# A change to a kernel

A Trainium2 kernel in Tile. Each change is traced through the code before it is run; then its result is given, and at the end why.

## The inputs

From the reference program:

~~~python
D_MODEL = 1024
BATCH = 1
SEQ = 1024
DEPTH = 1
DEC_BATCH = 8
DEC_SEQ = 8
PAST_LEN = 512
PAGE_SIZE = 128
N_BRANCH = 4
MIX_W = D_MODEL // 4
SB_HEADS = 4
SB_HD = MIX_W // SB_HEADS
SB_BLOCK = 128
SB_BIAS_INIT = -7.0
CONV_W = 3
RW_HD = 64
RW_HEADS = MIX_W // RW_HD
RW_DECAY_LORA = 32
RW_A_LORA = 32
RW_G_LORA = 64
RW_COLS = 3 * MIX_W + RW_DECAY_LORA + RW_A_LORA + RW_G_LORA
RW_GN_EPS = 64e-5
CHUNK = 128
SGU_GROUPS = 4
SGU_GD = MIX_W // SGU_GROUPS
N_MEM = 256
X_HEADS = 4
X_HD = D_MODEL // X_HEADS
D_FF = 4 * D_MODEL
ALPHA = (2 * DEPTH) ** 0.25
BETA = (8 * DEPTH) ** -0.25
LN_EPS = 1e-5
OFF_B = 3 * MIX_W
OFF_C = 6 * MIX_W
OFF_D = OFF_C + RW_COLS
IN_COLS = OFF_D + 2 * MIX_W
kernel_name = 'stickbreak_conv_rwkv7_sgu_hybrid_step'
~~~

The reference program's inputs, by name, type and shape:

~~~text
x_prompt: float32 [1, 1024, 1024]
x_sample: float32 [8, 8, 1024]
mem_prompt: float32 [1, 256, 1024]
cache_k: float32 [1, 40, 128, 4, 64]
cache_v: float32 [1, 40, 128, 4, 64]
page_table: int32 [8, 4]
cache_mem_k: float32 [1, 8, 256, 4, 256]
cache_mem_v: float32 [1, 8, 256, 4, 256]
state_conv: float32 [1, 8, 2, 256]
state_wkv: float32 [1, 8, 4, 64, 64]
state_shift: float32 [1, 8, 896]
w_in: float32 [1, 1024, 2944]
sb_bias: float32 [1, 4]
w_gate: float32 [1, 1024, 4096]
b_gate: float32 [1, 4096]
w_branch: float32 [1, 4, 256, 1024]
w_o: float32 [1, 1024, 1024]
conv_w: float32 [1, 3, 256]
rw_mu: float32 [1, 896]
rw_w0: float32 [1, 256]
rw_w2: float32 [1, 32, 256]
rw_a0: float32 [1, 256]
rw_a2: float32 [1, 32, 256]
rw_g2: float32 [1, 64, 256]
rw_kk: float32 [1, 256]
rw_ka: float32 [1, 256]
rw_rk: float32 [1, 4, 64]
rw_gn_g: float32 [1, 256]
rw_gn_b: float32 [1, 256]
sgu_ln_g: float32 [1, 256]
sgu_ln_b: float32 [1, 256]
sgu_ws: float32 [1, 4, 128, 128]
sgu_b: float32 [1, 4, 128]
w_mq: float32 [1, 1024, 1024]
w_mk: float32 [1, 1024, 1024]
w_mv: float32 [1, 1024, 1024]
w_mo: float32 [1, 1024, 1024]
w_up: float32 [1, 1024, 4096]
w_down: float32 [1, 4096, 1024]
ln1_g: float32 [1, 1024]
ln1_b: float32 [1, 1024]
ln2_g: float32 [1, 1024]
ln2_b: float32 [1, 1024]
ln3_g: float32 [1, 1024]
ln3_b: float32 [1, 1024]
~~~

## The kernel

This version passes the check below. Parts that the changes do not touch are left out, as marked.

~~~python
from contextlib import ExitStack
import numpy as np
import concourse.bass as bass
import concourse.tile as tile
from concourse import mybir
F32 = mybir.dt.float32
F32R = mybir.dt.float32r
I32 = mybir.dt.int32
AF = mybir.ActivationFunctionType
ALU = mybir.AluOpType
AX = mybir.AxisListType
PSUM = bass.MemoryType.PSUM
DRAM = bass.MemoryType.DRAM
T = 1088
NP = 1024
CH = ((0, 384), (384, 384), (768, 320))
DEC = float(np.exp(-0.5))
ALPHA = float(2.0 ** 0.25)
C_BG, C_CONV, C_MU, C_W0, C_A0, C_KK, C_KA, C_RK, C_GNG, C_GNB, C_SB = 0, 32, 38, 45, 47, 49, 51, 53, 55, 57, 59
NVEC = 63
CTEMPS = 7
HR = (slice(0, 64), slice(64, 128))
def sv(a, x):
    return a.rearrange("p (s x) -> p s x", x=x)
class Kern:
    def __init__(self, ctx, tc, I, O, dbg=None):
        self.ctx, self.tc, self.nc, self.I, self.O, self.dbg = ctx, tc, tc.nc, I, O, dbg
        self.wk2 = False
    def pool(self, name, bufs=1, **kw):
        if kw.get("space") is not DRAM:
            kw["reuse_waits"] = "tile"
        return self.tc.tile_pool(name=name, bufs=bufs, **kw)
    def g(self, name, shape=None, pool=None, dtype=F32):
        return (pool or self.gp).tile(shape or [128, 1152], dtype, name=name, tag="g")
# ... lines 35 to 37 left out
    def wk_ps(self, name="wk", tag="wk"):
        return self.psw.tile([128, 512], F32, name=name, tag=tag, bufs=2 if tag == "wk" and self.wk2 else None)
    def act_tables(self, after):
        ld = self.nc.scalar.preload_act_table_set("natural_log_exp_and_others")
        self.tc.add_manual_dep(ld.ins, after.ins.name, mybir.DependencyInfo(mybir.DependencyClass.NoSync, mybir.DependencyReason.DATA),
                               reason="the functions before it are in another set")
        return ld
    def split_w(self, src, eng=None, pool=None):
        nc = self.nc
        ph, pl = pool or (self.whi, self.wlo)
        raw = self.wraw.tile([128, 1024], F32, name="wraw", tag="raw")
# ... lines 49 to 54 left out
    def gemm_b(self, ps, n, w, x, kts=8, first=True, last=True):
# ... lines 56 to 62 left out
    def gemm_a(self, ps, n, t, act, w, kts=8):
# ... lines 64 to 84 left out
    def run(self):
        tc, nc, I, O = self.tc, self.nc, self.I, self.O
        ctx = self.ctx
        const = ctx.enter_context(self.pool("const"))
        self.dr = ctx.enter_context(self.pool("scratch", space=DRAM))
        self.wraw = ctx.enter_context(self.pool("wraw", 2))
# ... lines 91 to 94 left out
        self.sm = s_w.enter_context(self.pool("small", 2))
        self.lo_eng = nc.gpsimd
        ident = self.ident = const.tile([128, 128], F32, name="ident")
        vec = self.vec = const.tile([128, NVEC], F32, name="vec")
        eps = self.eps = const.tile([128, 4], F32, name="eps")
# ... lines 100 to 104 left out
        nc.sync.dma_start(vec, I["vec"])
        nc.sync.dma_start(ident, I["ident"])
        nc.vector.memset(eps[:, 0:1], 1e-5)
        nc.vector.memset(eps[:, 1:2], 64e-5)
        nc.vector.memset(eps[:, 2:3], 1.0)
        self.hC = self.dr.tile([128, 7, 1097], F32, name="hC")
        self.hD = self.dr.tile([128, 9, 512], F32, name="hD")
# ... lines 112 to 117 stand in the diff
        self.db = s_db.enter_context(self.pool("db", 3))
        s_c = ExitStack()
        self.tp = s_c.enter_context(self.pool("ctemps", 1, side="right"))
        cc = s_c.enter_context(self.pool("cC", side="right"))
        self.psw = s_c.enter_context(self.pool("psc", 1, space=PSUM))
        self.psa = s_c.enter_context(self.pool("psa", 1, space=PSUM))
        self.wk2 = True
        self.h_c(cc)
# ... lines 126 to 146 stand in the diff
        self.pw = s_pw.enter_context(self.pool("pw", 3))
        self.psw = s_m.enter_context(self.pool("psg", 3, space=PSUM))
        self.lo_eng = nc.vector
        mix = self.gates()
        s_x.close()
        s_pw.close()
        s_act = ExitStack()
# ... lines 154 to 158 left out
        self.psw = ctx.enter_context(self.pool("psw2", 4, space=PSUM))
# ... lines 160 to 162 left out
        nc, I = self.nc, self.I
# ... lines 164 to 171 left out
    def h_tile(self, src, chunks=(0, 1, 2), w=None):
# ... lines 173 to 179 left out
    def h_a(self):
        nc, I, O = self.nc, self.I, self.O
# ... lines 182 to 193 left out
        st = [self.g("stv", [128, 9, 128], self.db) for _ in range(2)]
# ... lines 195 to 205 left out
        for pr in range(2):
            nc.gpsimd.dma_start(self.vA[pr], st[pr].rearrange("p a b -> p (a b)"))
            nc.gpsimd.dma_start(O["v"][pr], st[pr].rearrange("p a b -> p (a b)"))
    def sb_chunk(self, ps, w, bias, carry, mask):
        nc = self.nc
        z, e, s = (self.ab.tile([128, 512], F32, name=x, tag=x) for x in ("z", "e", "s"))
        nc.scalar.activation(z[:, :w], ps, AF.Identity, bias=bias)
        nc.vector.tensor_scalar(e[:, :w], z[:, :w], 40.0, None, op0=ALU.min)
        nc.scalar.activation(e[:, :w], e[:, :w], AF.Exp)
        nc.scalar.activation(e[:, :w], e[:, :w], AF.Ln, bias=self.eps[:, 2:3])
        nc.vector.tensor_max(e[:, :w], z[:, :w], e[:, :w])
        if mask:
            mo, mw, m, neg = mask
            nc.vector.tensor_mul(e[:, mo:mo + mw], e[:, mo:mo + mw], m)
        rev = e[:, :w][:, ::-1]
        nc.vector.tensor_tensor_scan(s[:, :w][:, ::-1], rev, rev, carry if carry is not None else 0.0, op0=ALU.add, op1=ALU.max)
        nc.gpsimd.tensor_sub(z[:, :w], z[:, :w], s[:, :w])
        if mask:
# ... lines 224 to 334 stand in the diff
            col = lambda j: self.vec[:, C_CONV + 2 * j + pr:C_CONV + 2 * j + pr + 1]
            zp = self.g("zp", pool=db)
            smp = zp[:, 1026:1106].rearrange("p (s x) -> p s x", x=10)
            nc.vector.memset(zp[:, 0:2], 0.0)
            stc = self.sm.tile([128, 16], F32, name="stc", tag="stc")
# ... lines 340 to 366 left out
    def h_d(self):
        nc, I = self.nc, self.I
        for half in range(2):
            w = [self.split_w(I["w_d"][half * 2 + j]) for j in range(2)]
            wd = lambda kt: tuple(a[:, (kt % 4) * 256:(kt % 4) * 256 + 256] for a in w[kt // 4])
            for t0 in (0, 4, 8):
                st = self.g("stD", [128, 4, 256], self.db)
                nt = min(4, 9 - t0)
                for t in range(t0, t0 + nt):
                    ps = self.mm_ps()
                    self.gemm_a(ps, 256, t, self.xact, wd)
                    d = st[:, t - t0, :]
                    if t < 8:
                        nc.scalar.copy(d, ps[:, :256])
                    else:
                        nc.scalar.copy(d[0:64], ps[64:128, :256])
                        nc.vector.tensor_add(d[0:64], d[0:64], ps[0:64, :256])
# ... lines 384 to 390 stand in the diff
        nc.sync.dma_start(sb, I["sgu_b"])
        ws = dp.tile([128, 4, 128], F32, name="ws")
        nc.sync.dma_start(ws.rearrange("p a b -> p (a b)"), I["sgu_ws"])
        w8 = dp.tile([64, 4, 64], F32, name="ws8")
        nc.sync.dma_start(w8.rearrange("p a b -> p (a b)"), I["sgu_ws8"])
        tm = dp.tile([128, 192], F32, name="tmask")
# ... lines 397 to 438 stand in the diff
        for i in range(ng):
            nc.vector.bn_stats(st[:P, i, :], d[:, i * 512:min(n, i * 512 + 512)])
# ... lines 441 to 448 stand in the diff
    def ct(self, name, tag="t"):
        return self.tp.tile([128, 2, 264], F32, name=name, tag=tag, bufs=CTEMPS if tag == "t" else 4)
    def cf(self, name, n, tag="t"):
        return self.ct(name, tag).rearrange("p r n -> p (r n)")[:, :2 * n].rearrange("p (r n) -> p r n", n=n)
    def h_c(self, cc):
        nc, I, O = self.nc, self.I, self.O
# ... lines 455 to 457 left out
        st, w = {}, {}
# ... lines 459 to 462 left out
        def part(m, chunks):
            smp = sv(st[m][:, 1025:1097], 9)
# ... lines 465 to 473 left out
        order = (6, 2, 3, 0, 1, 4, 5)
# ... lines 475 to 489 left out
    def branch_c(self, cc):
        nc, I, O = self.nc, self.I, self.O
        vec = self.vec
        self.cc = cc
# ... lines 494 to 498 left out
        for t, x in ((cm, "cmask"), (self.lw, "lora"), (self.smask, "smask"), (self.te, "teye")):
            nc.sync.dma_start(t, I[x])
        nc.vector.tensor_scalar(self.omu, vec[:, C_MU:C_MU + 7], -1.0, 1.0, op0=ALU.mult, op1=ALU.add)
# ... lines 502 to 525 stand in the diff
        n, x, o, w = (64, 8, 1025, 72) if smp else (256, 64, 256 * c, 257)
        ns = n // x
        V = lambda q, pr: vec[:, q + pr:q + pr + 1]
        flat = lambda a: a.rearrange("p r n -> p (r n)")
        by = lambda a: a.rearrange("p r (s x) -> p (r s) x", x=x)
        d = {"c": c, "n": n, "x": x, "ns": ns}
# ... lines 532 to 552 left out
        sg, a = self.cf("sg", n), self.cf("aa", n)
        for rows, dst, b in ((slice(0, 32), sg, C_W0), (slice(32, 64), a, C_A0)):
            ps = self.wk_ps("lo")
            for pr in range(2):
                nc.tensor.matmul(ps[:, pr * 256:pr * 256 + n], self.lw[rows, 128 * pr:128 * pr + 128], tl[rows, :n], start=True, stop=True)
            for pr in range(2):
                last = nc.scalar.activation(dst[:, pr], ps[:, pr * 256:pr * 256 + n], AF.Sigmoid, bias=V(b, pr))
        self.act_tables(last)
# ... lines 561 to 569 stand in the diff
            nc.scalar.mul(kk[:, pr], k[:, pr], V(C_KK, pr))
        nc.scalar.activation(rn, kk, AF.Square)
        ps = headsum(rn)
        nc.vector.tensor_scalar(rn, ps, 1e-24, None, op0=ALU.max)
        nc.scalar.activation(rn, rn, AF.Ln)
        nc.scalar.activation(rn, rn, AF.Exp, scale=-0.5)
        nc.vector.tensor_mul(kk, kk, rn)
        at, bh, kh, v = (self.cf(q, n, "v") for q in ("at", "bh", "kh", "v"))
        rt = flat(cc.tile([128, 2, 256], F32, name="rt", tag="rt", bufs=2))[:, :2 * n].rearrange("p (r n) -> p r n", n=n)
        nc.vector.scalar_tensor_tensor(by(at), by(kk), -1.0, Pp[:, :, 0:x], op0=ALU.mult, op1=ALU.mult)
        nc.gpsimd.tensor_mul(bh, kk, a)
        nc.vector.tensor_mul(bh, bh, Pi)
        for pr in range(2):
            nc.vector.tensor_scalar(a[:, pr], a[:, pr], 1.0, V(C_KA, pr), op0=ALU.subtract, op1=ALU.mult)
        nc.vector.scalar_tensor_tensor(k, a, 1.0, k, op0=ALU.add, op1=ALU.mult)
# ... lines 585 to 592 stand in the diff
        nc.sync.dma_start(raw[:, :, :w], self.hC[:, 4:6, o:o + w])
        for i in range(2):
            mu, om = vec[:, C_MU + 4 + i:C_MU + 5 + i], self.omu[:, 4 + i:5 + i]
            if smp:
                cur, prev, out = sv(raw[:, i, 0:72], 9)[:, :, 1:9], sv(raw[:, i, 0:72], 9)[:, :, 0:8], sv(v[:, i], 8)
# ... lines 598 to 601 left out
        ps = headsum(r)
# ... lines 603 to 605 left out
        d.update(at=at, bh=bh, kh=kh, v=v, rt=rt)
        return d
    def c_blocks(self, d):
        nc, cm, cc = self.nc, self.cm, self.cc
        smp = d["c"] == 4
        nblk, nb = (1, 64) if smp else (2, 128)
        at, bh, kh, rt, v = (d[q] for q in ("at", "bh", "kh", "rt", "v"))
        tok = d["tok"] = cc.tile([128, 4, 4, 128], F32, name="tok", tag="tok", bufs=2)
        Mrb = d["Mrb"] = cc.tile([128, 4, 2, 128], F32, name="Mrb", tag="Mrb", bufs=2)
        U = d["U"] = cc.tile([128, 2, 2, 2, 64], F32, name="U", tag="U", bufs=2)
        Y = d["Y"] = cc.tile([128, 2, 256], F32, name="Y", tag="Y", bufs=2)
# ... lines 617 to 621 left out
        for pr in range(2):
# ... lines 623 to 645 left out
    def c_solve(self, d):
        nc, cc, c = self.nc, self.cc, d["c"]
        L = d["L"]
        Ld = self.dr.tile([4, 8, 32, 32], F32, name="Ld", tag=f"Ld{c}")
        Li = cc.tile([128, 32, 32], F32, name="Li", tag="Li")
        Ti = cc.tile([128, 8, 32], F32, name="Ti", tag="Ti")
        tp = cc.tile([128, 8, 32], F32, name="tpr", tag="tpr")
        for q in range(4):
            nc.sync.dma_start(Ld[q].rearrange("i s t -> s i t"), L[32 * q:32 * q + 32, :, :, 32 * q:32 * q + 32].rearrange("s b h t -> s (b h) t"))
        for e in range(4):
            nc.sync.dma_start(Li[32 * e:32 * e + 32], Ld.rearrange("q i s t -> (q i) s t"))
        if c < 4:
            Lf = L.rearrange("p b h t -> p (b h) t")
            nc.gpsimd.tensor_mul(Lf, Lf, self.cm[:, None, 384:512].to_broadcast([128, 8, 128]))
        nc.gpsimd.tensor_copy(Ti, self.te)
        nc.gpsimd.memset(Li.rearrange("p a b -> p (a b)")[:, 0::33], 1.0)
        tf = tp.rearrange("p a s -> p (a s)")
        for t in range(1, 32):
            h = t // 4 + 1
            tv = tf[:, :h * (t + 1)].rearrange("p (a s) -> p a s", s=t + 1)
            nc.vector.tensor_mul(tv, Ti[:, 0:h, 0:t + 1], Li[:, 0:t + 1, t:t + 1].rearrange("p s o -> p o s").to_broadcast([128, h, t + 1]))
            nc.vector.tensor_reduce(Ti[:, 0:h, t:t + 1], tv, axis=AX.X, op=ALU.add)
        Td = self.dr.tile([4, 8, 8, 4, 32], F32, name="Td", tag=f"Td{c}")
        for e in range(4):
            nc.sync.dma_start(Td[:, :, :, e, :].rearrange("q i l t -> (q i) l t"), Ti[32 * e:32 * e + 32])
        TT = d["TT"] = cc.tile([128, 8, 128], F32, name="TT", tag="TT")
        nc.gpsimd.memset(TT, 0.0)
        for q in range(4):
            nc.sync.dma_start(TT[32 * q:32 * q + 32, :, 32 * q:32 * q + 32], Td[q].rearrange("i l e t -> (l e) i t"))
    def c_uw(self, d):
        nc, cc = self.nc, self.cc
        smp = d["c"] == 4
        nblk, nb = (1, 64) if smp else (2, 128)
        TT, U, L = d["TT"], d["U"], d["L"]
        WT = d["WT"] = cc.tile([128, 2, 256], F32, name="WT", tag="WT")
# ... lines 681 to 696 left out
        for pr, b, pb, atok in work:
# ... lines 698 to 701 left out
            for hh in range(2):
                nc.tensor.matmul(ps[HR[hh], 128:128 + nb], atok[:, HR[hh]], TT[:nb, 2 * pb + hh, :nb], start=True, stop=True)
            nc.scalar.copy(U[:nb, b, :, pr, :], ps[:nb, 0:128].rearrange("p (h i) -> p h i", h=2))
            nc.scalar.copy(WT[:, pr, cs], ps[:, 128:128 + nb])
    def c_chain(self, d, S):
        nc, cc = self.nc, self.cc
        pairs = [(pr, hh) for pr in range(2) for hh in range(2)]
# ... lines 709 to 714 stand in the diff
            st = self.psa.tile([128, 2, 512], F32, name="st", tag="st")
            yps, sn = st[:, 0, 128:256], st[:, 1, 128:256]
            for pr, hh in pairs:
                nc.tensor.matmul(st[q, hh, cols(pr)], WT[HR[hh], pr, ts], S[HR[hh], pr, :], start=True, stop=True)
            nc.vector.tensor_add(two(SA)[q], st[q, :, 0:128], two(U[:, b])[q])
            tmp = cc.tile([128, 2, 64], F32, name="tmpS", tag="tmpS", bufs=2)
# ... lines 721 to 727 left out
            S2 = cc.tile([128, 2, 64], F32, name="S", tag="S", bufs=2)
# ... lines 729 to 733 left out
            S = S2
        return S
    def c_sample(self, d):
        nc, I, O, cm, cc = self.nc, self.I, self.O, self.cm, self.cc
        tok, Mrb, U, WT, rt, Y, pc = (d[q] for q in ("tok", "Mrb", "U", "WT", "rt", "Y", "pc"))
        for pr in range(2):
# ... lines 740 to 766 left out
    def c_norm(self, d):
        nc, vec, cc, n = self.nc, self.vec, self.cc, d["n"]
        V = lambda q, pr: vec[:, q + pr:q + pr + 1]
        c0 = NP if d["c"] == 4 else 256 * d["c"]
        Y = d["Y"][:, :, :n]
        q, bo = (cc.tile([128, 2, 256], F32, name=x, tag=x)[:, :, :n] for x in ("gnq", "bor"))
        nc.sync.dma_start(bo, self.bonus[:, :, c0:c0 + n])
        ps = self.wk_ps("gn")
        pv = ps[:, :2 * n].rearrange("p (r n) -> p r n", n=n)
        nc.tensor.matmul(pv, self.bones, Y, start=True, stop=True)
        nc.vector.scalar_tensor_tensor(Y, pv, -1.0 / 64, Y, op0=ALU.mult, op1=ALU.add)
        nc.scalar.activation(q, Y, AF.Square)
        ps = self.wk_ps("gn")
        pv = ps[:, :2 * n].rearrange("p (r n) -> p r n", n=n)
        nc.tensor.matmul(pv, self.bones, q, start=True, stop=True)
        nc.scalar.activation(q, pv, AF.Ln, bias=self.eps[:, 1:2], scale=1.0 / 64)
        nc.scalar.activation(q, q, AF.Exp, scale=-0.5)
        nc.vector.tensor_mul(Y, Y, q)
        for pr in range(2):
            nc.scalar.activation(Y[:, pr], Y[:, pr], AF.Identity, scale=V(C_GNG, pr), bias=V(C_GNB, pr))
        nc.gpsimd.tensor_add(Y, Y, bo)
        ps = self.wk_ps("gt")
        for pr in range(2):
# ... lines 790 to 796 stand in the diff
            raw = self.wraw.tile([128, 1024], F32, name="mraw", tag="raw")
            nc.sync.dma_start(raw, I["memT"][j])
            h = mp.tile([128, 4, 256], F32R, name=f"memh{j}")
            l = mp.tile([128, 4, 256], F32R, name=f"meml{j}")
            rv = raw.rearrange("p (k n) -> p k n", n=256)
            nc.scalar.copy(h, rv)
            nc.vector.tensor_sub(l, rv, h.bitcast(F32))
            mh.append(h)
            ml.append(l)
        x = lambda kt: (mh[kt // 4][:, kt % 4, :], ml[kt // 4][:, kt % 4, :])
        for m in range(8):
# ... lines 808 to 815 stand in the diff
                ps = self.mm_ps()
                tk = slice(t * 128, t * 128 + 128)
                steps = []
                for kt in range(8):
                    wh, wl = (a[:, (kt % 4) * 256:(kt % 4) * 256 + 256] for a in w[kt // 4])
                    xh, xl = x(kt)
# ... lines 822 to 829 stand in the diff
        order = (3, 1, 2, 0)
        def load(i):
            bh = [self.g("bhi", pool=mp, dtype=F32R) for _ in range(2)]
            bl = [self.g("blo", pool=mp, dtype=F32R) for _ in range(2)]
            for c, (c0, n) in enumerate(CH):
# ... lines 835 to 841 left out
        nxt = load(order[0])
        for gi, i in enumerate(order):
            bh, bl, pw = nxt
            for m in range(8):
                ms = slice(m * 128, m * 128 + 128)
                hi, lo = self.split_w(I["w_gate"][8 * i + m])
                if m == 4 and gi < 3:
                    nxt = load(order[gi + 1])
                for c, (c0, n) in enumerate(CH):
# ... lines 851 to 857 left out
                    sg = mp.tile([128, 384], F32, name="sg", tag="sg", bufs=3)
# ... lines 859 to 866 left out
        return self.split_w(src, pool=(self.pw, self.pw))
# ... lines 868 to 884 left out
        gb = [self.g("lng", [128, 1024]), self.g("lnb", [128, 1024])]
# ... lines 886 to 926 left out
    def softmax(self, ps, name="pT"):
        nc, sm = self.nc, self.sm
        v = ps.rearrange("p (h k) -> p h k", k=256)
        mx = sm.tile([128, 2], F32, name="mx", tag="mx")
        nc.vector.tensor_reduce(mx, v, axis=AX.X, op=ALU.max)
# ... lines 932 to 946 left out
    def rest(self, act):
        nc, I, O, ctx = self.nc, self.I, self.O, self.ctx
        self.whi = ctx.enter_context(self.pool("whi2", 4))
        self.wlo = ctx.enter_context(self.pool("wlo2", 4))
        self.sm = ctx.enter_context(self.pool("small2", 2))
        self.gp = ctx.enter_context(self.pool("g3", 11))
        rows = lambda d: (lambda t: d[t * 128:min(T, t * 128 + 128)])
# ... lines 954 to 961 stand in the diff
            nc.gpsimd.dma_start(self.x1d[t][:P], y[t][:P])
        x1 = self.to_act(y)
        q = [self.g("q") for _ in range(8)]
        at = self.new_act()
        sT = self.wk_ps("ssT")
# ... lines 967 to 976 left out
        def sample_weights():
            st = self.sm.tile([128, 512], F32, name="sT", tag="p")
# ... lines 979 to 1068 left out
        gb = [self.g("lng", [128, 1024]), self.g("lnb", [128, 1024])]
        for i in range(2):
            nc.sync.dma_start(gb[i], I["ln"][4 + i])
        for t in range(9):
            P = 128 if t < 8 else 64
# ... lines 1074 to 1078 left out
def _consts():
# ... lines 1080 to 1089 left out
    cm[:64, 512:576] = (c8 & (s < t))[:64, :64]
    cm[:64, 576:640] = (c8 & (s <= t))[:64, :64]
    cm[:64, 640:648] = np.arange(64)[:, None] // 8 == np.arange(8)[None]
# ... lines 1093 to 1105 stand in the diff
    sm = np.concatenate([np.arange(512) % 64 != 0, np.arange(128) % 8 != 0]).astype(f)
    return {"cmask": cm, "amask": am, "tmask": tm, "smask": np.tile(sm, (128, 1)), "teye": te.reshape(128, 8, 32), "ident": np.eye(128, dtype=f)}
def _prep(a):
    x = np.concatenate([a["x_prompt"][0], a["x_sample"].reshape(64, 1024)])
    xT = x.T.reshape(8, 128, T).transpose(1, 0, 2)
# ... lines 1111 to 1125 left out
    d["w_mv"] = quarter(a["w_mv"][0])
    d["w_up"] = _ktiles(a["w_up"][0], 128).reshape(32, 128, 1024)
    d["w_down"] = a["w_down"][0].reshape(32, 128, 1024)
# ... lines 1129 to 1136 stand in the diff
    cols = lambda v: v.reshape(-1, 128).T
    rep = lambda v: np.tile(v.reshape(1, -1), (128, 1))
    d["vec"] = np.concatenate([cols(a["b_gate"][0]), cols(a["conv_w"][0]), cols(a["rw_mu"][0]), cols(a["rw_w0"][0]),
                               cols(a["rw_a0"][0]), cols(a["rw_kk"][0]), cols(a["rw_ka"][0]), cols(a["rw_rk"][0]),
                               cols(a["rw_gn_g"][0]), cols(a["rw_gn_b"][0]), rep(a["sb_bias"][0])], 1)
    d["ln"] = np.stack([rep(a[k][0]) for k in ("ln1_g", "ln1_b", "ln2_g", "ln2_b", "ln3_g", "ln3_b")])
    d["sgu_ln"] = np.concatenate([rep(a["sgu_ln_g"][0]), rep(a["sgu_ln_b"][0])], 1)
    ws = a["sgu_ws"][0]
    d["sgu_ws"] = ws.transpose(2, 0, 1).reshape(128, 512)
    w8 = np.zeros((8, 8, 4, 8, 8), ws.dtype)
# ... lines 1147 to 1150 left out
    sb = np.zeros((128, 8), b.dtype)
    sb[:, 0:4] = b
    sb[:64, 4:8] = np.tile(b[:8], (8, 1))
# ... lines 1154 to 1161 left out
def _post(o):
    kT = o["kT"].reshape(256, T).T
    v = o["v"].reshape(2, 128, 9, 128).transpose(2, 1, 0, 3).reshape(1152, 256)
    mk = o["mkT"].transpose(1, 0, 2).reshape(1024, 256).T
    mv = o["mv"].transpose(1, 0, 2).reshape(256, 1024)
# ... lines 1167 to 1178 left out
    return tuple(np.ascontiguousarray(x) for x in out)
# ... lines 1180 to 1193 left out
~~~

## The check

Each version is built for the chip and then run in the instruction-level simulator with its race detector on. The run must end, and the outputs must be finite and agree with the reference within bounds. A version can fail by a data race, a semaphore race, a deadlock, NaN or inf, wrong values, a read of memory that it has not written, or a refusal by the build. The simulator fills memory that was never written with NaN and refuses most reads of bytes that still belong to an earlier tile. Tile gives a tile its slot at its first write; tiles of one tag take their slots in the order in which the code first writes them, while other ready work may be reordered; a deadlock over slots is found when the kernel is built. The race detector takes semaphore waits and drains, with what follows from them, as order. Queue order serves between TensorE's matmuls and transposes, except in the row-tile case below; on another engine it does not order a compute instruction's write after an earlier compute instruction's read, whatever the distance. It also counts as data races, when nothing orders them, two engines on one PSUM bank and 32-partition quadrant, reads included; two matmuls from different row tiles of one tiling mode into one bank and quadrant; and two Pool instructions in which different Q7 cores both read or both write the same 16 partitions, the cores being counted from each operand's start partition. A wait on an engine's compute instruction covers its earlier compute instructions. Most reads of SBUF or PSUM bytes last written under another tensor's name are refused, padding included.

## Change 1, to the kernel above

~~~diff
--- before.py
+++ after.py
@@ -112,6 +112,7 @@
         self.qk = self.dr.tile([4, 128, T], F32, name="qk")
         self.vA = self.dr.tile([2, 128, 1152], F32, name="vA")
         self.br = [self.dr.tile([2, 128, T], F32, name=f"br{i}") for i in range(4)]
+        self.mkv = self.dr.tile([2, 128, 2048], F32, name="mkv")
         self.bonus = self.dr.tile([128, 2, T], F32, name="bonus")
         self.x1d = self.dr.tile([9, 128, 1024], F32, name="x1d")
         s_db = ExitStack()
@@ -126,21 +127,21 @@
         self.branch_c(cc)
         self.wk2 = False
         s_c.close()
+        self.h_d()
         self.h_a()
-        self.h_d()
-        s_d = ExitStack()
-        self.psw = s_d.enter_context(self.pool("psdd", 2, space=PSUM))
-        self.branch_d(s_d.enter_context(self.pool("dD", side="right")))
-        s_d.close()
+        self.branch_b()
+        s_db.close()
         s_a = ExitStack()
         self.gp = s_a.enter_context(self.pool("gA", 6, side="right"))
-        self.ab = s_a.enter_context(self.pool("aslots", 4, side="right"))
+        self.ab = s_a.enter_context(self.pool("aslots", 3, side="right"))
         ca = s_a.enter_context(self.pool("cA", side="right"))
         self.psw = s_a.enter_context(self.pool("psA", 1, space=PSUM))
-        self.branch_a(ca)
+        with self.pool("dD", side="right") as dp:
+            self.branch_d(dp)
+            self.branch_a(ca)
+        with self.pool("memx") as mp:
+            self.mem_kv(mp)
         s_a.close()
-        self.branch_b()
-        s_db.close()
         s_m = ExitStack()
         self.mp = s_m.enter_context(self.pool("mixp", 16))
         s_pw = ExitStack()
@@ -224,111 +225,114 @@
             nc.gpsimd.tensor_add(z[:, mo:mo + mw], z[:, mo:mo + mw], neg)
         nc.scalar.activation(z[:, :w], z[:, :w], AF.Exp)
         return z, s
-    def transpose_sb(self, src, n):
+    def transpose_sb(self, blocks):
         nc = self.nc
         dst = self.ab.tile([128, 4, 128], F32, name="wT", tag="wT")
-        nb = (n + 127) // 128
-        rows = min(n, 128)
+        nb, rows = len(blocks), blocks[0].shape[-1]
         ps = self.psw.tile([128, 512], F32, name="wtp", tag="wtp", bufs=2)
-        for j in range(nb):
-            nc.tensor.transpose(ps[:rows, j * 128:j * 128 + 128], src[:, j * 128:j * 128 + rows], self.ident)
+        for j, b in enumerate(blocks):
+            nc.tensor.transpose(ps[:rows, j * 128:j * 128 + 128], b, self.ident)
         nc.vector.tensor_copy(dst[:rows, :nb, :], ps[:rows, :nb * 128].rearrange("p (j q) -> p j q", q=128))
         return dst
     def branch_a(self, ca):
         nc, I = self.nc, self.I
-        am = ca.tile([128, 385], F32, name="am")
+        am = ca.tile([128, 387], F32, name="am")
         nc.sync.dma_start(am, I["amask"])
-        pt = ca.tile([128, 32], I32, name="pt")
+        pt = ca.tile([128, 40], I32, name="pt")
         nc.sync.dma_start(pt, I["page_table"])
-        ptf = ca.tile([128, 32], F32, name="ptf")
+        ptf = ca.tile([128, 40], F32, name="ptf")
         nc.vector.tensor_copy(ptf, pt)
-        nc.vector.tensor_scalar(ptf, ptf, 128.0, am[:, 384:385], op0=ALU.mult, op1=ALU.add)
-        rows = ca.tile([128, 32], I32, name="rows")
+        nc.vector.tensor_scalar(ptf[:, 0:32], ptf[:, 0:32], 128.0, am[:, 384:385], op0=ALU.mult, op1=ALU.add)
+        nc.vector.tensor_scalar(ptf[:, 32:40], ptf[:, 32:40], 32.0, am[:, 385:386], op0=ALU.mult, op1=ALU.add)
+        rows = ca.tile([128, 40], I32, name="rows")
         nc.vector.tensor_copy(rows, ptf)
-        own = []
+        pairs, own = [], []
         for pr in range(2):
             qT, kT, v = self.g("qT"), self.g("kT"), self.g("v", [128, 9, 128])
             nc.sync.dma_start(qT[:, :T], self.qk[pr])
             nc.sync.dma_start(kT[:, :T], self.qk[2 + pr])
             nc.sync.dma_start(v.rearrange("p a b -> p (a b)"), self.vA[pr])
             nc.gpsimd.tensor_scalar(qT[:, :T], qT[:, :T], 0.125, None, op0=ALU.mult)
-            nc.scalar.preload_act_table_set("natural_log_exp_and_others")
-            for i in range(8):
-                n = (i + 1) * 128
-                yps = self.wk_ps("yps", "y")
-                carry = [None, None]
-                for o in range(i // 4 * 512, -1, -512):
-                    w = min(512, n - o)
-                    zps = [self.psw.tile([128, 512], F32, name="z", tag="z", bufs=3) for _ in range(2)]
-                    for hh in range(2):
-                        R = slice(64 * hh, 64 * hh + 64)
-                        nc.tensor.matmul(zps[hh][:, :w], qT[R, i * 128:i * 128 + 128], kT[R, o:o + w], start=True, stop=True)
-                    for hh in range(2):
-                        R = slice(64 * hh, 64 * hh + 64)
-                        wt, S = self.sb_chunk(zps[hh][:, :w], w, self.vec[:, C_SB + 2 * pr + hh:C_SB + 2 * pr + hh + 1], carry[hh],
-                                              (i * 128 - o, 128, am[:, 0:128], am[:, 128:256]) if carry[hh] is None else None)
-                        carry[hh] = S[:, 0:1]
-                        wT = self.transpose_sb(wt, w)
-                        for j in range(w // 128):
-                            nc.tensor.matmul(yps[R, 0:128], v[:, o // 128 + j, R], wT[:, j, :], start=o == i // 4 * 512 and j == 0,
-                                             stop=o == 0 and j == w // 128 - 1)
-                yo = self.ab.tile([128, 128], F32, name="yo", tag="yo")
-                nc.scalar.copy(yo, yps[:, 0:128])
-                nc.gpsimd.dma_start(self.br[0][pr][:, i * 128:i * 128 + 128], yo)
-            qx = ca.tile([128, 1152], F32, name=f"qx{pr}")
-            nc.gpsimd.memset(qx, 0.0)
-            qo = ca.tile([128, 128], F32, name=f"qo{pr}")
-            nc.gpsimd.memset(qo, 0.0)
+            pairs.append((qT, kT, v))
+            qb = ca.tile([128, 8, 2, 8], F32, name=f"qb{pr}")
+            nc.gpsimd.memset(qb, 0.0)
             for hh in range(2):
-                R = slice(64 * hh, 64 * hh + 64)
-                nc.vector.tensor_copy(qx[R, 64 * hh:64 * hh + 1088].rearrange("p (s x) -> p s x", x=136)[:, :, 0:8],
-                                      qT[R, NP:T].rearrange("p (s q) -> p s q", q=8))
-                nc.vector.tensor_copy(qo[R, 64 * hh:64 * hh + 64], qT[R, NP:T])
+                nc.vector.tensor_copy(qb[HR[hh], :, hh, :], sv(qT[HR[hh], NP:T], 8))
             kv = ca.tile([128, 192], F32, name=f"kv{pr}")
             nc.vector.tensor_copy(kv[:, 0:64], kT[:, NP:T])
             nc.vector.tensor_copy(kv[0:64, 64:192], v[0:64, 8, :])
-            own.append((qx, qo, kv))
-        self.sample_a(own, am, rows)
-    def sample_a(self, own, am, rows):
+            own.append((qb.rearrange("p s h q -> p (s h q)"), kv))
+        self.sample_a(own, am, rows, ca)
+        for pr in range(2):
+            qT, kT, v = pairs[pr]
+            for i4 in range(2):
+                yo = self.ab.tile([128, 4, 128], F32, name="yo", tag="yo", bufs=1)
+                for i in range(4 * i4, 4 * i4 + 4):
+                    n = (i + 1) * 128
+                    yps = self.wk_ps("yps", "y")
+                    carry = [None, None]
+                    for o in range(i // 4 * 512, -1, -512):
+                        w = min(512, n - o)
+                        zps = [self.psw.tile([128, 512], F32, name="z", tag="z", bufs=2) for _ in range(2)]
+                        for hh in range(2):
+                            nc.tensor.matmul(zps[hh][:, :w], qT[HR[hh], i * 128:i * 128 + 128], kT[HR[hh], o:o + w], start=True, stop=True)
+                        for hh in range(2):
+                            wt, S = self.sb_chunk(zps[hh][:, :w], w, self.vec[:, C_SB + 2 * pr + hh:C_SB + 2 * pr + hh + 1], carry[hh],
+                                                  (i * 128 - o, 128, am[:, 0:128], am[:, 128:256]) if carry[hh] is None else None)
+                            first, carry[hh] = carry[hh] is None, S[:, 0:1]
+                            wT = self.transpose_sb([wt[:, j * 128:j * 128 + 128] for j in range(w // 128)])
+                            for j in range(w // 128):
+                                nc.tensor.matmul(yps[:, HR[hh]], wT[:, j, :], v[:, o // 128 + j, HR[hh]], start=first and hh == 0 and j == 0,
+                                                 stop=o == 0 and hh == 1 and j == w // 128 - 1)
+                    nc.vector.tensor_copy(yo[:, i % 4, :], yps[:, 0:128])
+                yT = self.transpose_sb([yo[:, j, :] for j in range(4)])
+                nc.gpsimd.dma_start(self.br[0][pr, :, i4 * 512:i4 * 512 + 512], yT.rearrange("p j q -> p (j q)"))
+    def sample_a(self, own, am, rows, ca):
         nc, I = self.nc, self.I
-        zp = [self.psw.tile([128, 512], F32, name="zp", tag="z", bufs=3) for _ in range(2)]
+        gather = lambda t, src, j: nc.gpsimd.indirect_dma_start(t, None, src, bass.IndirectOffsetOnAxis(ap=rows[:, j:j + 1], axis=0))
+        zT = [self.psw.tile([128, 4, 128], F32, name="zT", tag="z", bufs=2) for _ in range(2)]
         for s in range(8):
             for j in range(4):
-                kp = self.ab.tile([128, 256], F32, name="kp", tag="pg", bufs=4)
-                nc.gpsimd.indirect_dma_start(kp, None, I["kpages"], bass.IndirectOffsetOnAxis(ap=rows[:, 4 * s + j:4 * s + j + 1], axis=0))
+                kp = self.ab.tile([128, 256], F32, name="kp", tag="kp", bufs=4)
+                gather(kp, I["kpages"], 4 * s + j)
                 for pr in range(2):
-                    nc.tensor.matmul(zp[pr][:, 128 * j:128 * j + 128], own[pr][0][:, 128 * s:128 * s + 128], kp[:, 128 * pr:128 * pr + 128],
-                                     start=s == 0 and j == 0, stop=s == 7 and j == 3)
+                    nc.tensor.matmul(zT[pr][:, j, 16 * s:16 * s + 16], kp[:, 128 * pr:128 * pr + 128], own[pr][0][:, 16 * s:16 * s + 16],
+                                     start=True, stop=True)
         wTs, yps = [], []
         for pr in range(2):
-            qx, qo, kv = own[pr]
-            zo = self.psw.tile([128, 512], F32, name="zo", tag="z", bufs=3)
-            nc.tensor.matmul(zo[:, 0:64], qo, kv[:, 0:64], start=True, stop=True)
-            bias = self.sm.tile([128, 1], F32, name="sbb", tag="sbb")
+            qb, kv = own[pr]
+            zs = self.ab.tile([128, 4, 128], F32, name="zs", tag="zs", bufs=1)
+            nc.vector.tensor_copy(zs, zT[pr])
+            zp = self.psw.tile([128, 512], F32, name="zp", tag="wtp", bufs=2)
+            for j in range(4):
+                nc.tensor.transpose(zp[:, 128 * j:128 * j + 128], zs[:, j, :], self.ident)
+            zo = self.wk_ps("zo", "y")
+            nc.tensor.matmul(zo[:, 0:64], qb, kv[:, 0:64], start=True, stop=True)
+            bias = ca.tile([128, 1], F32, name=f"sbb{pr}")
+            sb = self.vec[:, C_SB + 2 * pr:C_SB + 2 * pr + 2]
+            nc.vector.tensor_sub(bias, sb[:, 1:2], sb[:, 0:1])
+            nc.vector.scalar_tensor_tensor(bias, bias, am[:, 386:387], sb[:, 0:1], op0=ALU.mult, op1=ALU.add)
+            wo, S = self.sb_chunk(zo[:, 0:64], 64, bias, None, (0, 64, am[:, 256:320], am[:, 320:384]))
+            wp, _ = self.sb_chunk(zp, 512, bias, S[:, 0:1], None)
+            wT, wTo = self.transpose_sb([wp[:, u::4] for u in range(4)]), self.transpose_sb([wo[:, 0:64]])
+            wTs.append(wT)
+            if pr == 0:
+                ysp = self.psw.tile([128, 512], F32, name="ysp", tag="d", bufs=1)
+            y = ysp[:, 128 * pr:128 * pr + 128]
+            nc.tensor.matmul(y, kv[0:64, 64:192], wTo[0:64, 0, :], start=pr == 0, stop=False)
+            yps.append(y)
+        for s in range(8):
+            vp = self.ab.tile([128, 4, 256], F32, name="vp", tag="vp", bufs=1)
+            gather(vp.rearrange("p u f -> p (u f)"), I["vpages"], 32 + s)
+            for u in range(4):
+                for pr in range(2):
+                    nc.tensor.matmul(yps[pr][:, 16 * s:16 * s + 16], vp[:, u, 128 * pr:128 * pr + 128], wTs[pr][:, u, 16 * s:16 * s + 16],
+                                     start=False, stop=s == 7 and u == 3 and pr == 1)
+        for pr in range(2):
+            yo = self.ab.tile([128, 64], F32, name="yos", tag="yos", bufs=2)
             for hh in range(2):
-                R = slice(64 * hh, 64 * hh + 64)
-                nc.vector.tensor_copy(bias[R], self.vec[R, C_SB + 2 * pr + hh:C_SB + 2 * pr + hh + 1])
-            wo, S = self.sb_chunk(zo[:, 0:64], 64, bias, None, (0, 64, am[:, 256:320], am[:, 320:384]))
-            wp, _ = self.sb_chunk(zp[pr][:, :], 512, bias, S[:, 0:1], None)
-            wT, wTo = self.transpose_sb(wp, 512), self.transpose_sb(wo, 64)
-            wTs.append(wT)
-            y = self.psw.tile([128, 512], F32, name="yps", tag="z", bufs=3)
-            nc.tensor.matmul(y[:, 0:128], kv[0:64, 64:192], wTo[0:64, 0, :], start=True, stop=False)
-            yps.append(y)
-        cols = lambda a, s: a.rearrange("p (h x) -> p h x", x=64)[:, :, 8 * s:8 * s + 8]
-        for s in range(8):
-            for j in range(4):
-                vp = self.ab.tile([128, 256], F32, name="vp", tag="pg", bufs=4)
-                nc.gpsimd.indirect_dma_start(vp, None, I["vpages"], bass.IndirectOffsetOnAxis(ap=rows[:, 4 * s + j:4 * s + j + 1], axis=0))
-                for pr in range(2):
-                    nc.tensor.matmul(cols(yps[pr][:, 0:128], s), vp[:, 128 * pr:128 * pr + 128], cols(wTs[pr][:, j, :], s),
-                                     start=False, stop=s == 7 and j == 3)
-        for pr in range(2):
-            yo = self.ab.tile([128, 64], F32, name="yos", tag="yos")
-            for hh in range(2):
-                R = slice(64 * hh, 64 * hh + 64)
-                nc.scalar.copy(yo[R], yps[pr][R, 64 * hh:64 * hh + 64])
-            nc.gpsimd.dma_start(self.br[0][pr][:, NP:T], yo)
+                nc.vector.tensor_copy(sv(yo[HR[hh]], 8), yps[pr][HR[hh], 0:128].rearrange("p (s h q) -> p s h q", h=2, q=8)[:, :, hh, :])
+            nc.gpsimd.dma_start(self.br[0][pr, :, NP:T], yo)
     def branch_b(self):
         nc, I, O, db = self.nc, self.I, self.O, self.db
         for pr in range(2):
@@ -384,7 +388,7 @@
                 P = 128 if t0 < 8 else 64
                 nc.gpsimd.dma_start(self.hD[:P, t0:t0 + nt, half * 256:half * 256 + 256], st[:P, :nt])
     def branch_d(self, dp):
-        nc, I, O, db = self.nc, self.I, self.O, self.db
+        nc, I, O = self.nc, self.I, self.O
         gb = dp.tile([128, 2, 256], F32, name="sgln")
         nc.sync.dma_start(gb.rearrange("p a b -> p (a b)"), I["sgu_ln"])
         sb = dp.tile([128, 8], F32, name="sgub")
@@ -397,42 +401,32 @@
         nc.sync.dma_start(tm, I["tmask"])
         nc.vector.tensor_mul(ws, ws, tm[:, None, 0:128].to_broadcast([128, 4, 128]))
         nc.vector.tensor_mul(w8, w8, tm[0:64, None, 128:192].to_broadcast([64, 4, 64]))
-        u, v = [], []
-        for i, (t0, nt) in enumerate(((0, 4), (4, 4), (8, 1))):
-            P = 128 if t0 < 8 else 64
-            for hf, lst in enumerate((u, v)):
-                d = dp.tile([128, nt, 256], F32, name=f"uv{hf}{i}")
-                nc.sync.dma_start(d[:P], self.hD[:P, t0:t0 + nt, hf * 256:hf * 256 + 256])
-                nc.scalar.activation(d[:P], d[:P], AF.Gelu_apprx_tanh)
-                lst.append(d)
-        for t in range(9):
-            P = 128 if t < 8 else 64
-            self.layer_norm(v[t // 4][:P, t % 4, :], P, 256, gb[:P, 0, :], gb[:P, 1, :])
-        nc.gpsimd.dma_start(O["chunk_v"], v[2][0:64, 0, :])
-        for g in range(4):
-            e = slice(64 * g, 64 * g + 64)
-            ps = self.wk_ps()
-            for hf in range(2):
-                pv = ps[:, 256 * hf:256 * hf + 256].rearrange("p (c e) -> p c e", e=64)
-                nc.tensor.matmul(pv, ws[:, g, :], v[hf][:, :, e], start=True, stop=True)
-                nc.vector.scalar_tensor_tensor(u[hf][:, :, e], pv, sb[:, g:g + 1], u[hf][:, :, e], op0=ALU.add, op1=ALU.mult)
-            ps = self.wk_ps()
-            nc.tensor.matmul(ps[0:64, 0:64], w8[:, g, :], v[2][0:64, 0, e], start=True, stop=True)
-            nc.vector.scalar_tensor_tensor(u[2][0:64, 0, e], ps[0:64, 0:64], sb[0:64, 4 + g:5 + g], u[2][0:64, 0, e],
-                                           op0=ALU.add, op1=ALU.mult)
-        for pr in range(2):
-            f = slice(128 * pr, 128 * pr + 128)
-            yT = dp.tile([128, T], F32, name="yTD", tag="yTD", bufs=2)
-            for hf in range(2):
-                ps = self.wk_ps()
-                for j in range(4):
-                    nc.tensor.transpose(ps[:, j * 128:j * 128 + 128], u[hf][:, j, f], self.ident)
-                nc.scalar.copy(yT[:, hf * 512:hf * 512 + 512], ps)
-            ps = self.wk_ps()
-            nc.tensor.transpose(ps[:, 0:64], u[2][0:64, 0, f], self.ident[0:64, 0:64])
-            nc.scalar.copy(yT[:, NP:T], ps[:, 0:64])
-            nc.gpsimd.dma_start(self.br[3][pr], yT)
-    def layer_norm(self, d, P, n, g, b, eng2=None):
+        for t0, nt in ((0, 4), (4, 4), (8, 1)):
+            P, w, b0 = (128, ws, 0) if t0 < 8 else (64, w8, 4)
+            u, v = (dp.tile([128, 4, 256], F32, name=x, tag=x) for x in ("du", "dv"))
+            for hf, d in enumerate((u, v)):
+                nc.sync.dma_start(d[:P, :nt], self.hD[:P, t0:t0 + nt, hf * 256:hf * 256 + 256])
+                last = nc.scalar.activation(d[:P, :nt], d[:P, :nt], AF.Gelu_apprx_tanh)
+            self.act_tables(last)
+            for t in range(nt):
+                self.layer_norm(v[:P, t, :], P, 256, gb[:P, 0, :], gb[:P, 1, :])
+            if t0 == 8:
+                nc.gpsimd.dma_start(O["chunk_v"], v[0:64, 0, :])
+            for g in range(4):
+                e = slice(64 * g, 64 * g + 64)
+                ps = self.psw.tile([128, 512], F32, name="dg", tag="d", bufs=1)
+                pv = ps[:P, 0:64 * nt].rearrange("p (c e) -> p c e", e=64)
+                nc.tensor.matmul(pv, w[:, g, :], v[:P, :nt, e], start=True, stop=True)
+                nc.vector.scalar_tensor_tensor(u[:P, :nt, e], pv, sb[:P, b0 + g:b0 + g + 1], u[:P, :nt, e], op0=ALU.add, op1=ALU.mult)
+            for pr in range(2):
+                ps = self.psw.tile([128, 512], F32, name="dtr", tag="d", bufs=1)
+                for j in range(nt):
+                    nc.tensor.transpose(ps[:, j * 128:j * 128 + P], u[:P, j, 128 * pr:128 * pr + 128], self.ident[:P, :P])
+                n = 512 if nt == 4 else 64
+                yT = dp.tile([128, 512], F32, name="yTD", tag="yTD", bufs=2)
+                nc.scalar.copy(yT[:, :n], ps[:, :n])
+                nc.gpsimd.dma_start(self.br[3][pr, :, t0 * 128:t0 * 128 + n], yT[:, :n])
+    def layer_norm(self, d, P, n, g, b):
         nc = self.nc
         ng = (n + 511) // 512
         st = self.sm.tile([128, 2, 6], F32, name="bn", tag="bn")
@@ -441,8 +435,8 @@
         mv = self.sm.tile([128, 2], F32, name="mv", tag="bnmv")
         nc.vector.bn_aggr(mv[:P], st[:P, :ng, :])
         rs = self.sm.tile([128, 1], F32, name="rs", tag="bnrs")
-        nc.scalar.activation(rs[:P], mv[:P, 1:2], AF.Sqrt, bias=self.eps[:P, 0:1])
-        nc.vector.reciprocal(rs[:P], rs[:P])
+        nc.scalar.activation(rs[:P], mv[:P, 1:2], AF.Ln, bias=self.eps[:P, 0:1])
+        nc.scalar.activation(rs[:P], rs[:P], AF.Exp, scale=-0.5)
         nc.vector.tensor_scalar(d, d, mv[:P, 0:1], rs[:P], op0=ALU.subtract, op1=ALU.mult)
         nc.vector.tensor_mul(d, d, g)
         nc.gpsimd.tensor_add(d, d, b)
@@ -502,24 +496,23 @@
         self.bones = cm[:, 0:128]
         S = cc.tile([128, 2, 64], F32, name="S", tag="S", bufs=2)
         nc.vector.memset(S, 0.0)
-        D = [self.c_pre(0)]
-        for c in range(5):
-            d = D[c]
-            if c == 0:
-                self.c_blocks(d)
-                self.c_solve(d)
-            if c < 4:
-                D.append(self.c_pre(c + 1))
+        order = (0, 4, 1, 2, 3)
+        d = self.c_pre(0)
+        self.c_blocks(d)
+        self.c_solve(d)
+        for i, c in enumerate(order):
+            nxt = self.c_pre(order[i + 1]) if i < 4 else None
             self.c_uw(d)
             if c < 4:
                 S = self.c_chain(d, S)
-                self.c_blocks(D[c + 1])
-                self.c_solve(D[c + 1])
             else:
                 self.c_sample(d)
+            if nxt:
+                self.c_blocks(nxt)
+                self.c_solve(nxt)
             self.c_norm(d)
-            if c == 3:
-                nc.gpsimd.dma_start(O["p_wkv"], S)
+            d = nxt
+        nc.gpsimd.dma_start(O["p_wkv"], S)
     def c_pre(self, c):
         nc, vec, cc = self.nc, self.vec, self.cc
         smp = c == 4
@@ -561,9 +554,23 @@
         k = shifted(2, 2, "xk")
         nc.vector.tensor_tensor_scan(flat(sg), self.smask[:, 512:640] if smp else self.smask[:, 0:512], flat(sg), 0.0, op0=ALU.mult, op1=ALU.add)
         Pp = flat(self.ct("Pp"))[:, :2 * ns * (x + 1)].rearrange("p (s x) -> p s x", x=x + 1)
-        nc.gpsimd.memset(Pp[:, :, 0:1], 1.0)
-        nc.scalar.activation(Pp[:, :, 1:x + 1], by(sg), AF.Exp, scale=-DEC)
-        nc.scalar.activation(sg, sg, AF.Exp, scale=DEC)
+        pc = d["pc"] = cc.tile([128, 2, 8], F32, name="pc", tag="pc", bufs=2)
+        sx = by(sg)
+        if smp:
+            nc.gpsimd.memset(Pp[:, :, 0:1], 0.0)
+            nc.vector.tensor_copy(Pp[:, :, 1:x + 1], sx)
+            nc.gpsimd.tensor_copy(pc, sx[:, :, x - 1].rearrange("p (r s) -> p r s", r=2))
+        else:
+            mid = sx[:, :, 31:32]
+            nc.vector.tensor_sub(Pp[:, :, 1:x + 1], sx, mid.to_broadcast([128, 2 * ns, x]))
+            nc.gpsimd.tensor_scalar(Pp[:, :, 0:1], mid, -1.0, None, op0=ALU.mult)
+            end, m4 = (a.rearrange("p (r s) -> p r s", r=2) for a in (Pp[:, :, x], sx[:, :, 31]))
+            nc.gpsimd.tensor_add(pc[:, :, 0:3], end[:, :, 0:3], m4[:, :, 1:4])
+            nc.gpsimd.tensor_copy(pc[:, :, 3:4], end[:, :, 3:4])
+            nc.gpsimd.tensor_copy(pc[:, :, 4:5], m4[:, :, 0:1])
+        nc.scalar.activation(pc[:, :, 0:8 if smp else 5], pc[:, :, 0:8 if smp else 5], AF.Exp, scale=-DEC)
+        nc.scalar.activation(sx, Pp[:, :, 1:x + 1], AF.Exp, scale=DEC)
+        nc.scalar.activation(Pp, Pp, AF.Exp, scale=-DEC)
         Pi = sg
         kk, rn = self.cf("kkv", n), self.cf("rn", n)
         for pr in range(2):
@@ -585,8 +592,6 @@
         nc.gpsimd.tensor_mul(kh, k, Pi)
         r = shifted(0, 2, "xr")
         nc.vector.tensor_mul(by(rt), by(r), Pp[:, :, 1:x + 1])
-        pc = d["pc"] = cc.tile([128, 2, 8], F32, name="pc", tag="pc", bufs=2)
-        nc.gpsimd.tensor_copy(pc[:, :, :ns], Pp[:, :, x].rearrange("p (r s) -> p r s", r=2))
         for pr in range(2):
             nc.vector.scalar_tensor_tensor(r[:, pr], r[:, pr], V(C_RK, pr), k[:, pr], op0=ALU.mult, op1=ALU.mult)
         raw = self.ct("raw")
@@ -709,6 +714,9 @@
         two = lambda a: a.rearrange("p h r i -> p h (r i)")
         cols = lambda pr: slice(64 * pr, 64 * pr + 64)
         tok, Mrb, U, WT, rt, Y, pc = (d[q] for q in ("tok", "Mrb", "U", "WT", "rt", "Y", "pc"))
+        S2 = cc.tile([128, 2, 64], F32, name="S", tag="S", bufs=2)
+        nc.vector.tensor_mul(S2, S, pc[:, :, 4:5].to_broadcast([128, 2, 64]))
+        S = S2
         for kx in range(4):
             b, q, ts = kx // 2, HR[kx % 2], slice(64 * kx, 64 * kx + 64)
             SA = cc.tile([128, 2, 2, 64], F32, name="SA", tag="SA", bufs=2)
@@ -790,7 +798,7 @@
             nc.tensor.matmul(ps[:, pr * n:pr * n + n], self.lw[64:128, 128 * pr:128 * pr + 128], d["tl"][64:128, :n], start=True, stop=True)
         nc.vector.tensor_mul(Y, Y, ps[:, :2 * n].rearrange("p (r n) -> p r n", n=n))
         nc.gpsimd.dma_start(self.br[2][:, :, c0:c0 + n].rearrange("r p n -> p r n"), Y)
-    def mem_kv(self, mk, mv, mp):
+    def mem_kv(self, mp):
         nc, I, O = self.nc, self.I, self.O
         mh, ml = [], []
         for j in range(2):
@@ -808,8 +816,10 @@
             hi, lo = self.split_w(I["w_mk"][m])
             ps = self.mm_ps()
             self.gemm_b(ps, 256, lambda kt: (hi[:, kt * 128:kt * 128 + 128], lo[:, kt * 128:kt * 128 + 128]), x)
-            nc.scalar.copy(mk[:, m, :], ps[:, :256])
-        nc.gpsimd.dma_start(O["mkT"], mk)
+            st = mp.tile([128, 256], F32, name="mst", tag="mst", bufs=2)
+            nc.scalar.copy(st, ps[:, :256])
+            for o in (self.mkv[0][:, m * 256:m * 256 + 256], O["mkT"][:, m, :]):
+                nc.sync.dma_start(o, st)
         for qd in range(4):
             w = [self.split_w(I["w_mv"][qd, j]) for j in range(2)]
             for t in range(2):
@@ -822,8 +832,10 @@
                     steps += [(xh[:, tk], wh), (xl[:, tk], wh), (xh[:, tk], wl)]
                 for i, (p, q) in enumerate(steps):
                     nc.tensor.matmul(ps[:, :256], p, q, start=i == 0, stop=i == len(steps) - 1)
-                nc.scalar.copy(mv[:, t, qd * 256:qd * 256 + 256], ps[:, :256])
-        nc.gpsimd.dma_start(O["mv"], mv)
+                st = mp.tile([128, 256], F32, name="mst", tag="mst", bufs=2)
+                nc.scalar.copy(st, ps[:, :256])
+                for o in (self.mkv[1][:, t * 1024 + qd * 256:t * 1024 + qd * 256 + 256], O["mv"][:, t, qd * 256:qd * 256 + 256]):
+                    nc.sync.dma_start(o, st)
     def gates(self):
         nc, I, mp = self.nc, self.I, self.mp
         mix = [self.g("mix", pool=mp) for _ in range(8)]
@@ -954,8 +966,8 @@
         s_mk = ExitStack()
         pm = s_mk.enter_context(self.pool("mkv"))
         mk, mv = pm.tile([128, 8, 256], F32, name="mk"), pm.tile([128, 2, 1024], F32, name="mv")
-        with self.pool("memx") as mp:
-            self.mem_kv(mk, mv, mp)
+        nc.sync.dma_start(mk.rearrange("p m n -> p (m n)"), self.mkv[0])
+        nc.sync.dma_start(mv.rearrange("p m n -> p (m n)"), self.mkv[1])
         y = self.out_proj(act, I["w_o"], rows(I["xtok"]), 0)
         for t in range(9):
             P = 128 if t < 8 else 64
@@ -1093,13 +1105,13 @@
     te = np.zeros((4, 32, 8, 32), f)
     for u in range(32):
         te[u % 4, :, u // 4, u] = 1
-    am = np.zeros((128, 385), f)
-    am[:, 384] = i
+    am = np.zeros((128, 387), f)
     am[:, 0:128] = t < s
     am[:, 128:256] = np.where(t < s, 0.0, -1e30)
-    own = ((s % 64) // 8 == t // 8) & (t % 8 < s % 8)
+    own = (s // 16 == t // 8) & (t % 8 < s % 8)
     am[:, 256:320] = own[:, :64]
     am[:, 320:384] = np.where(own, 0.0, -1e30)[:, :64]
+    am[:, 384], am[:, 385], am[:, 386] = i, i % 32, i // 8 % 2
     tm = np.zeros((128, 192), f)
     tm[:, 0:128] = s <= t
     tm[:64, 128:192] = (c8 & (s <= t))[:64, :64]
@@ -1129,8 +1141,9 @@
     d["memT"] = a["mem_prompt"][0].T.reshape(2, 4, 128, 256).transpose(0, 2, 1, 3).reshape(2, 128, 1024)
     ck = a["cache_k"][0]
     d["kpages"] = ck.reshape(40, 128, 2, 128).transpose(0, 3, 2, 1).reshape(5120, 256)
-    d["vpages"] = a["cache_v"][0].reshape(5120, 256)
-    d["page_table"] = np.tile(a["page_table"].reshape(1, 32), (128, 1))
+    d["vpages"] = a["cache_v"][0].reshape(1280, 1024)
+    pt = a["page_table"]
+    d["page_table"] = np.concatenate([np.tile(pt.reshape(1, 32), (128, 1)), np.repeat(pt.T, 32, 0)], 1)
     cmk = a["cache_mem_k"][0]
     d["cmk"] = cmk.reshape(8, 256, 2, 2, 2, 128).transpose(0, 2, 5, 3, 4, 1).reshape(8, 2, 128, 1024)
     d["cmv"] = a["cache_mem_v"][0].reshape(8, 2, 128, 1024)
~~~

### Trace

1. The hunks in order.
- Hunk 1 adds DRAM tile `mkv`.
- Hunk 2 runs `h_d` before `h_a`, moves `branch_b` earlier, closes `db` earlier, sets `aslots` to 3, nests `dD`, and moves `mem_kv` to `memx` before the gates.
- Hunk 3 rewrites `transpose_sb`, `branch_a` and `sample_a` (PSUM tags z 2, wtp 2, y 1, d 1; SBUF tags kp, vp, zs, yo, yos).
- Hunks 4 and 5 make `branch_d` loop over groups with `du`, `dv`, `yTD`.
- Hunk 6 gives `layer_norm` Ln and Exp.
- Hunk 7 sets chunk order (0, 4, 1, 2, 3).
- Hunks 8 to 10 shift the decay to the middle of each 64 and add `pc` column 4.
- Hunks 11 to 14 stage mk and mv through `mkv`.
- The last hunks change the masks, `vpages` and `page_table`.

2. Pools. Does the nesting hold? Left: `db` closes after `branch_b`, its last user; the new `branch_d` no longer names `db`. Right: `gA`, `aslots`, `cA`, `dD`; `dD` closes before `memx` opens on the left, then `s_a` closes. The new right side is about 27.6 KB of `gA`, 37 KB of `aslots`, 5 KB of `cA` and 18 KB of `dD`, near 88 KB. The old peak was about 27.6 + 40 + 14 with 13.8 of `db`, near 95 KB. `memx` adds 18 KB after `dD` has gone. Nothing grows.

3. PSUM banks. Old `psA` had z 3, wtp 2, y 1, six. New: z 2, wtp 2, y 1, d 1, six again. `psdd` disappears.

4. Six slots in `gA`: `qT`, `kT`, `v` for two `pr` make exactly six, all held through the prompt loop. No seventh `self.g` is printed before the close, so this does not block.

5. Slots of `wT`, three. In `sample_a`: wT0, wTo0, wT1, wTo1. wT0 and wT1 live to the v loop, so wTo1 needs wTo0's slot. wTo0 is read by the `start=pr == 0` matmul into `ysp`, which needs tag d. The last d tile of `branch_d` ends with `nc.scalar.copy(yT[:, :n], ps[:, :n])` and depends on nothing in branch a. wTo0 is therefore freed, and slots come from a free pool. No cycle. The wtp pair: zp, wT's bank, then wTo's bank after zp's only reader, the first activation in `sb_chunk`.

6. Tag s with three slots: a row block holds s0 and s1 as carries; s2 reads s0; s3 needs s0, whose readers (scan of s2, the subtraction) are done by then. Tag z of PSUM: two `zT` tiles are held over the gather and freed by the two `zs` copies. `zs` and `yo` have one slot, each freed by its transposes.

7. Start flags of `yps`. Row block i=0: hh 0, j 0 has start; hh 1 has start False and columns 64:128. By the Trainium skill's PSUM page the first clears the bits of the whole bank, so hh 1 overwrites on first touch and accumulates later. At i=7 the second chunk, o=0, has `first` False for both heads and accumulates. `ysp`: pr 0 starts at columns 0:128, and pr 1 at 128:256 finds clear bits and overwrites. The v loop adds with no start between. Nothing else starts in that bank, since `ysp` holds it. The order of matmuls inside one tile is what the old `zp` with one start relied on as well, and bank-level dependencies hold it.

8. `zT`: 64 matmuls each with start and stop into separate 16-column spots. Start clears bits, not data, and no spot accumulates. The product is token by query: `kp` rows are dims, columns pr*128+token. Transposing slice j gives query rows and positions 128j+token. Right.

9. Query layout. `qb[HR[hh], :, hh, :]` puts query row at 16s+8h+q. Mask: `s // 16 == t // 8` and `t % 8 < s % 8`; for row 16s+8h+q the remainder mod 8 is q. `am[:, 386] = i // 8 % 2` is h, and the bias becomes sb0 + h(sb1-sb0). All three agree.

10. Value gather. `wp[:, u::4]` transposed puts position 4m+u on partition m. `vpages` row page*32+r holds tokens 4r to 4r+3, token u at columns 256u. Partition m needs page m//32, row m%32: `np.repeat(pt.T, 32, 0)` and `i % 32` with factor 32. m=0 is page 0 row 0; m=77 is page 2 row 13, positions 308+u; 2*128+52 is 308. m=127 is page 3 row 31. Correct. Column 32+s exists in the 40-wide `rows`.

11. Output. `yos` takes rows HR[hh] and columns (s, hh, q), giving 64 columns s*8+q as `br[0]` wants. In the prompt, `yps` is query by dim, four copies fill `yo`, and `transpose_sb` gives dim by query in 512 columns. Both halves are covered. `wTo[0:64]` is written with rows=64.

12. Row tiles. z matmuls at partitions 0 and 64 go to different z banks, and a bank is reused only after ScalarE has read it. In `ysp` both own-token matmuls sit on rows 0:64, and the rest use all 128 rows, a different mode.

13. `branch_d`. Last group: P 64, nt 1, `w8`, b0 4; pv is `ps[:64, 0:64]`; the transpose writes 64 columns; n=64 lands at 1024. First group: 256 columns per g, four transposes, 512 columns. Only `[:P, :nt]` is read of `du` and `dv`, and that was loaded. The scalar_tensor_tensor has one PSUM input. Layer norm: exp(-0.5 ln(var+eps)) equals the old value. Dropping `eng2` matters only to callers in left-out lines; the printed body did not use it.

14. Decay. With m the sum at index 31: Pp column 0 is -m, later ones s-m. `Pi` takes exp(DEC(s-m)) before Pp is overwritten. State must enter as S·exp(-DEC m): `pc` column 4 holds m0 and `c_chain` multiplies by it first. For k=0..2, end_k + m_{k+1} carries to the next shifted frame; k=3 uses end alone, giving the true state. Samples keep m=0 with column 0 zero, exp 1. Activated columns 0:5 are all written by slices 0:3, 3:4, 4:5. Cross-chunk products shrink in peak, so masked parts cannot overflow.

15. Chunk order. S from chunk 0 waits over chunk 4, with one of two slots left. Two-slot tags still see only current and next. Tag v's four are consumed by `c_blocks` before the next `c_pre`. Does chunk 4, now second in a fresh slot, read padding of `L` or `tok`? The lines that fill `L` (617 to 645) and `c_sample` (740 to 766) are left out. Printed reads in `c_uw` and `c_norm` use `[:nb]`, `:n` and a fully memset `TT`.

16. `mkv`. Eight writes of 256 columns fill row 0; t*1024+qd*256 over 2×4 fills row 1. `rest` reads both in full with matching layout. `mst` has two slots, each read by two sync DMAs. `split_w` still has its pools, since `gates` uses them later.

17. Weighing: no count, slot, mask or index disagrees. The riskiest new access is the four-token value gather, closed by the `np.repeat(pt.T, 32, 0)` and `i % 32` lines together with `wp[:, u::4]`. What remains open is the left-out part of chunk 4 in its new place. The forecast is a pass.

Verdict before the run: it passes the check (chance of passing: 79 in 100).

### Result

The version passed the check.

## Why change 1 passed

A near version deadlocked:

~~~text
DeadlockException: Deadlock detected!
Tile vp_5435 (needed by I-5438, InstDMACopy from kernel.py::292) is waiting for a slot of tag 'vp' (without tag= or offset=, a tile's tag is its name) of pool 'aslots' (bufs=1); all of that tag's slots are held by vp_5423.
Tile z_5571 (needed by I-5573, InstMatmult from kernel.py::278) is waiting for a slot of tag 'z' (without tag= or offset=, a tile's tag is its name) of pool 'psA' (bufs=2); all of that tag's slots are held by z_5529, z_5530.
Tile zo_5381 (needed by I-5382, InstMatmult from kernel.py::310) is waiting for a slot of tag 'y' of pool 'psA' (bufs=1); all of that tag's slots are held by yps_5372.
[cut]
~~~

From that version to this one:

~~~diff
--- before.py
+++ after.py
@@ -284,5 +284,5 @@
                             for j in range(w // 128):
                                 nc.tensor.matmul(yps[:, HR[hh]], wT[:, j, :], v[:, o // 128 + j, HR[hh]], start=first and hh == 0 and j == 0,
-                                                 stop=o == 0 and j == w // 128 - 1)
+                                                 stop=o == 0 and hh == 1 and j == w // 128 - 1)
                     nc.vector.tensor_copy(yo[:, i % 4, :], yps[:, 0:128])
                 yT = self.transpose_sb([yo[:, j, :] for j in range(4)])
@@ -317,6 +317,8 @@
             wT, wTo = self.transpose_sb([wp[:, u::4] for u in range(4)]), self.transpose_sb([wo[:, 0:64]])
             wTs.append(wT)
-            y = self.wk_ps("yps", "y") if pr == 0 else self.psw.tile([128, 512], F32, name="ysp", tag="d", bufs=1)
-            nc.tensor.matmul(y[:, 0:128], kv[0:64, 64:192], wTo[0:64, 0, :], start=True, stop=False)
+            if pr == 0:
+                ysp = self.psw.tile([128, 512], F32, name="ysp", tag="d", bufs=1)
+            y = ysp[:, 128 * pr:128 * pr + 128]
+            nc.tensor.matmul(y, kv[0:64, 64:192], wTo[0:64, 0, :], start=pr == 0, stop=False)
             yps.append(y)
         for s in range(8):
@@ -326,5 +328,5 @@
                 for pr in range(2):
                     nc.tensor.matmul(yps[pr][:, 16 * s:16 * s + 16], vp[:, u, 128 * pr:128 * pr + 128], wTs[pr][:, u, 16 * s:16 * s + 16],
-                                     start=False, stop=s == 7 and u == 3)
+                                     start=False, stop=s == 7 and u == 3 and pr == 1)
         for pr in range(2):
             yo = self.ab.tile([128, 64], F32, name="yos", tag="yos", bufs=2)
~~~

The rule is the code's: tag y of `psA` has one slot, and a slot is freed only after its tile's last reader.

The place most easily broken is the second trip of `for pr in range(2):` in `sample_a`. It needs `zo = self.wk_ps("zo", "y")` again, while the output accumulators must live until the `yos` copies after the value loop.

In the near version the accumulator of `pr == 0` was `self.wk_ps("yps", "y")`. That tile, `yps_5372` in the message, held the only y slot. `zo_5381` waited for it. Its release needs the whole value loop, where each `vp`, on one slot, is held until the `pr == 1` matmuls that read it together with `wTs[1]` are done, and `wTs[1]` comes from the second `zo` through `S[:, 0:1]`. That closes the cycle.

The message's `vp_5435` waits on `vp_5423`, likely because the matmuls reading `vp_5423` need `wTs[1]`. `z_5571` is likely the prompt loop queued behind tag y.

Now `ysp` on tag d holds both accumulators in one bank, at columns 0:128 and 128:256, so `zo` is the only y tile here and goes once `sb_chunk` has read it. The d slot comes free after `branch_d`. Sharing the bank needs `start=pr == 0`: the Trainium skill's PSUM page says a starting matmul clears the written bits of the whole bank, so a second start would make later products overwrite the first sums.

On a chip. No chip run of this version is shown, and a pass in the simulator leaves that open.

The trace in hindsight. The forecast was right. Step 5 with step 7 came closest: `ysp` on tag d is free after `branch_d`, and one start serves both halves. One side reason, that of step 14, is wrong, though it does not change the verdict. Step 7 says that bank-level dependencies hold the order of the matmuls inside one tile; Tile gives two TensorE accesses to one bank queue order only, which is enough here. Step 14 says that cross-chunk products shrink in peak; only the single factors do, from about exp(64·DEC) to exp(32·DEC), while a masked product of two of them can still reach about exp(64·DEC), near 7e16, which fp32 holds. The weakness is an omission: step 3 counts y as one bank, but no step follows the second `zo` through tag y, which is exactly where the near version stuck. Step 15 rested on the left-out fills of `L` and `tok`, and on left-out `c_sample` lines; step 16's remark on the pools of `split_w` rests on left-out lines, and step 13 leaves the callers passing `eng2` open. The pass settles these in the simulator.

To carry over. When accumulators are held over a later loop, walk each single-slot PSUM tag through the second trip of the loop that creates them, and check that no tile needed to reach the release asks for the held tag; if they are merged into one bank on the same 32-partition quadrants, check that only the first matmul starts.
